# A change to a kernel

A Trainium2 kernel in raw Bass. Each change is traced through the code before it is run; then its result is given, and at the end why.

## The inputs

From the reference program:

~~~python
D_MODEL = 1024
BATCH = 1
SEQ = 128
DEPTH = 1
DEC_BATCH = 1
DEC_SEQ = 256
PAST_LEN = 128
GRID_W = 64
EPS = 1e-6
GLA_HEADS = 4
GLA_DK = 64
GLA_DV = 128
GLA_GATE_RANK = 16
GLA_GATE_NORM = 16.0
GLA_CHUNK = 32
GLA_KEY_W = GLA_HEADS * GLA_DK
GLA_VAL_W = GLA_HEADS * GLA_DV
MLA_HEADS = 4
Q_LORA = 256
KV_LORA = 128
NOPE_DIM = 64
ROPE_DIM = 32
V_DIM = 128
QK_DIM = NOPE_DIM + ROPE_DIM
MLA_OUT_W = MLA_HEADS * V_DIM
ROPE_THETA = 10000.0
ATTN_BLOCK = 128
MIX_W = GLA_VAL_W + MLA_OUT_W
IN_WIDTHS = (GLA_KEY_W, GLA_KEY_W, GLA_VAL_W, GLA_VAL_W, GLA_GATE_RANK, GLA_GATE_RANK, Q_LORA, KV_LORA, ROPE_DIM)
D_IN = sum(IN_WIDTHS)
N_EXPERTS = 64
TOP_K = 8
N_GROUPS = 8
TOPK_GROUPS = 4
D_EXPERT = 256
ROUTED_SCALE = 2.5
MOE_BLOCK = 128
kernel_name = 'hybrid_gla_mla_moe_diffusion_step'
~~~

The reference program's inputs, by name, type and shape:

~~~text
x_prompt: float32 [1, 128, 1024]
x_sample: float32 [1, 256, 1024]
c: float32 [1, 1024]
state_gla_fwd: float32 [1, 1, 4, 64, 128]
state_gla_bwd: float32 [1, 1, 4, 64, 128]
cache_mla_ckv: float32 [1, 1, 128, 128]
cache_mla_krope: float32 [1, 1, 128, 32]
c_ctx: float32 [1024]
w_ada: float32 [1, 1024, 6144]
b_ada: float32 [1, 6144]
g_norm1: float32 [1, 1024]
g_norm2: float32 [1, 1024]
w_in: float32 [1, 1024, 1984]
w_gk_fwd: float32 [1, 16, 256]
b_gk_fwd: float32 [1, 256]
w_gk_bwd: float32 [1, 16, 256]
b_gk_bwd: float32 [1, 256]
g_gla_out: float32 [1, 128]
g_q_lora: float32 [1, 256]
w_uq: float32 [1, 256, 384]
g_kv_lora: float32 [1, 128]
w_ukv: float32 [1, 128, 768]
g_qk_q: float32 [1, 96]
g_qk_k: float32 [1, 96]
w_out: float32 [1, 1024, 1024]
w_router: float32 [1, 1024, 64]
b_router: float32 [1, 64]
w_exp_gate: float32 [1, 64, 1024, 256]
w_exp_up: float32 [1, 64, 1024, 256]
w_exp_down: float32 [1, 64, 256, 1024]
w_sh_gate: float32 [1, 1024, 256]
w_sh_up: float32 [1, 1024, 256]
w_sh_down: float32 [1, 256, 1024]
~~~

## The kernel

This version passes the check below. Parts that the changes do not touch are left out, as marked.

~~~python
from contextlib import ExitStack
import numpy as np
import concourse.bass as bass
from concourse import mybir
F32 = mybir.dt.float32
F32R = mybir.dt.float32r
BF16 = mybir.dt.bfloat16
I32 = mybir.dt.int32
ALU = mybir.AluOpType
ACT = mybir.ActivationFunctionType
AX = mybir.AxisListType
P = 128
D = 1024
NC = D // P
NT = 3
TOK = NT * P
EPS = 1e-6
# ... lines 18 to 21 left out
NE, NG, TOPG, TOPK, DE = 64, 8, 4, 8, 256
SCALE_OUT = 2.5
# ... lines 24 to 28 left out
QPU = P // QTR
PAIR = 2 * P
WIDE = 14
NMAIN = NE // 2
# ... lines 33 to 35 left out
NJOB = NE + NOVER
QMAIN, QOVER = NMAIN * QPU, 2 * NOVER
GCOL = 2 * QPU + 2
def shape_constants():
    i = np.arange(P)
    ident = np.eye(P, dtype=np.float32)
    before = (i[:, None] <= i[None, :]).astype(np.float32)
    after = (i[:, None] >= i[None, :]).astype(np.float32)
# ... lines 44 to 58 left out
    unit, quarter = np.arange(NMAIN)[:, None], np.arange(QPU)[None, :]
    first = quarter < np.where(unit < WIDE, 3, 2)
    rankof = np.broadcast_to(np.where(first, unit, NE - 1 - unit).reshape(1, -1), (P, QMAIN))
    turned = np.array([0, 2, 1, 0])[None, :]
    within = np.where(unit < WIDE, turned, quarter % 2).reshape(1, -1)
# ... lines 64 to 94 left out
def build(nc, A, O):
    ctx = ExitStack()
    with ctx:
# ... lines 98 to 104 left out
        x_sb = at("x_sb", 10, [P, NT, D])
# ... lines 106 to 113 left out
        mixed = at("mixed", 34, [P, NT, D])
# ... lines 115 to 129 left out
        w_out = at("w_out", 124, [P, NC, D])
# ... lines 131 to 138 left out
        ada2 = [at("ada2a", 156, [P, 2 * D]), at("ada2b", 179, [P, 2 * D])]
# ... lines 140 to 148 left out
        sq = at("sq", 42, [P, D])
# ... lines 150 to 163 left out
        def sm(*shape):
            n = int(np.prod(shape))
            a = small[:, small_used[0]:small_used[0] + n]
            small_used[0] += n
            if len(shape) == 2:
                a = a.rearrange("p (a b) -> p a b", b=shape[1])
            if len(shape) == 3:
                a = a.rearrange("p (a b c) -> p a b c", b=shape[1], c=shape[2])
            return a
# ... lines 173 to 176 left out
        silu_c = sm(NC, 2)
        cexp = sm(2, NC)
        ss1 = sm(NT)
        v1 = sm(NT)
        r1 = sm(NT)
        t1 = sm(NT)
        modc = sm(2 * NC, 2)
        scale1 = sm(NC, 2)
# ... lines 185 to 187 left out
        ss2, v2, r2, t2 = sm(2, NT), sm(2, NT), sm(2, NT), sm(2, NT)
        ssk, vk, rk, tk = sm(4, MH), sm(4, MH), sm(4, MH), sm(4, MH)
        ssq, vq, rq, tq = sm(NT, MH), sm(NT, MH), sm(NT, MH), sm(NT, MH)
        sso, vo, ro, to = sm(NT, MH), sm(NT, MH), sm(NT, MH), sm(NT, MH)
        nmax, psum_p, rden = sm(NT, MH), sm(NT, MH), sm(NT, MH)
        gsm = sm(3, 12)
        gex = sm(3, 12)
        gtot = sm(2, NT)
        gqs = at("gqs", 9.0, [P, QK])
        ps = ctx.enter_context(nc.psum_tensor("ps", [P, 8, 512], F32))
        names = ("consts_in x_in cols_in w_mla_in w_qk_in w_v_in w_g_in w_u_in cache_in state_in brow_in bank0_zero modrow_zero "
                 "w_out_in silu_ready mod1_sb modT_done xn_ready h_ready xT_done xT_sb proj_done proj_sb "
                 "ada1_used misc_done misc_sb rn_in rn_ln rn_out cqn_ready ckv_ready gate_e gate_l gate_d "
                 "decay_ready qe_ready kend_ready smp_ready krope_ready key_ready qry_ready max_ready prob_ready "
                 "silu_g mix_ready ada2_done ada2_sb dve_chain act_chain pool_chain out_done zero_ready w_mla2_in w_qk2_in mod_cols mod_out gt1_in nm_in x10_in wo_done wo_sb hr_done hr_sb "
                 "mix_done lr_sb").split()
        S = {n: sem(n) for n in names}
        ada1_in = [sem(f"ada1_in{k}") for k in range(NC)]
        ada2_in = [sem(f"ada2_in{k}") for k in range(2)]
        gt1 = at("gt1", 164, [P, 2, D])
        add2 = at("add2", 172, [P, 2, D])
        mul2 = [at("mul2p", 16, [P, D]), at("mul2s", 180, [P, D])]
        xtmp = at("xtmp", 118, [P, D])
        w_router = at("w_router", 122, [P, NC, NE])
        x1 = at("x1", 46, [P, NT, D])
        sq3 = at("sq3", 186, [P, D])
        h2 = at("h2", 34, [P, NT, D])
        h2T = at("h2T", 62, [P, NC, TOK])
        xg = at("xg", 10, [P, 2, D])
        slot_row = at("slot_row", 18, [P, 2], I32)
        w_shgu = at("w_shgu", 94, [P, 2, NC, DE])
        w_shd = at("w_shd", 174, [P, 2, D])
# ... lines 220 to 222 left out
        acc = at("acc", 34, [P, NT, D])
# ... lines 224 to 226 left out
        jobs = at("jobs", 9.5, [1, NJOB + 2], I32)
# ... lines 228 to 230 left out
        raw_dn = [[at(f"raw_dn{k}{j}", 142 + 16 * k + 8 * j, [P, 2, D]) for j in range(2)] for k in range(2)]
        xs = at("xs", 46, [P, NC, PAIR])
        ys = at("ys", 54, [P, 2, D], F32R)
# ... lines 234 to 245 left out
        x1b = at("x1b", 10, [P, NT, D])
        gt2 = at("gt2", 22, [P, 2, D])
        h2_dram = nc.dram_tensor("h2_spill", [TOK, D], F32, kind="Internal").ap()
        x1_dram = nc.dram_tensor("x1_spill", [P, NT, D], F32, kind="Internal").ap()
        mod_dram = nc.dram_tensor("mod_spill", [4, 2, D], F32, kind="Internal").ap()
# ... lines 251 to 261 left out
        score, select, weight, picked = (rtile(NT, NE) for _ in range(4))
        top2 = rtile(NT * NG, 8)
        gscore, grank, gmask = rtile(NT, NG), rtile(NT, NG), rtile(NT, NG)
        gcmp, gcmp2 = rtile(NT, NG, NG), rtile(NT, NG, NG)
        top8 = rtile(NT, 8)
        wsum = rtile(NT)
        posp = rtile(NT, NE)
        ncol = rtile(2)
        rank, wide, narrow, cap, excess, ntile, base, end, pcount = (rtile(1) for _ in range(9))
        kcmp, ownm = rtile(NE), rtile(QMAIN)
        cmpc = rtile(TOK // SLOT)
        owner, owner2, offs = rtile(NOVER), rtile(NOVER), rtile(NOVER)
        poT, gaT = rtile(NT, P), rtile(NT, P)
        pcmp = rtile(NOVER // 4)
        slots = sm(4)
        gtok, gslot = slots[:, 0:2], slots[:, 2:4]
        next_slots = sm(4)
        gtmp = sm(2, 2 * QPU)
        maskb = rtb[:, 0:3 * NE].rearrange("p (t e) -> p t e", e=NE)
# ... lines 281 to 289 stand in the diff
        xg_in = [sem(f"xg_in{k}") for k in range(2)]
        gu_in = [sem(f"gu_in{k}") for k in range(2)]
        dn_in = [sem(f"dn_in{k}") for k in range(2)]
        block = ctx.enter_context(nc.Block())
        lat = [(0, 0), (1, 1), (1, 2)]
        misc = (["lrT"] + [f"z{k}" for k in range(4)] + ["ckvT", "cqT0", "cqT1"]
                + [f"kv{t}{n}" for t in range(4) for n in range(2)] + [f"qm{t}" for t in range(NT)]
                + [f"keyT{h}" for h in range(MH)] + [f"qryT{h}" for h in range(MH)]
                + ["A00", "A01", "kendT0", "kendT1", "U0", "U1", "p0T", "o0"] + [f"p1T{h}" for h in range(MH)]
                + ["A10", "A11", "pv0", "pv1", "o1", "mT00", "mT01"] + [f"p2T{h}" for h in range(MH)]
                + ["A20", "A21", "pv2", "mT10", "mT11", "o2", "mT20", "mT21"]
                + ["pos", "key", "tabR", "tabP", "tabG", "tabJ", "tabK", "start", "overR", "overJ", "overK"])
        misc_no = {n: k for k, n in enumerate(misc)}
        proj = ([f"mla{t}" for t in range(NT)] + [f"qk{k}" for k in range(4)] + [f"v{t}" for t in range(NT)]
                + [f"g{t}" for t in range(NT)] + ["s0"] + [f"s{t}{h}" for t in (1, 2) for h in range(MH)])
        proj_no = {n: k for k, n in enumerate(proj)}
        wo = [f"wo{t}{n}" for t in range(NT) for n in range(2)] + [f"sg{t}" for t in range(NT)]
# ... lines 307 to 309 left out
        hr_no = {n: k for k, n in enumerate(hr)}
# ... lines 311 to 317 left out
        def hbank(n, w=512):
            return ps[:, hr_no[n] % 2, 0:w]
        combos = [(0, 0), (1, 0), (0, 1), (1, 2)]
        @block.sync
        def _(sp):
# ... lines 323 to 328 left out
            w_ada = rows_pc(A["w_ada"][0], 6 * D)
            w_in = A["w_in"][0].rearrange("(c p) n -> p c n", p=P)
            low, high = slice(0, NC // 2), slice(NC // 2, NC)
            for h in range(2):
                for c in range(NC):
                    if h:
                        sp.wait_ge(S["ada1_used"], c + 1)
                    cols_ = w_ada[:, c, 0:2 * D].rearrange("p (j n) -> p j n", j=2)[:, :, h * 512:(h + 1) * 512]
# ... lines 337 to 352 left out
            bias = A["b_ada"][0:1, 2 * D:].rearrange("a (j n m) -> a j n m", n=4, m=512)
# ... lines 354 to 358 left out
            for k in range(NADA):
# ... lines 360 to 362 left out
                sp.dma_start(ada2[k % 2][:], w_ada[:, c, (2 + 2 * j) * D:(4 + 2 * j) * D]).then_inc(ada2_in[k % 2], 16)
# ... lines 364 to 371 left out
            load(w_out[:], rows_pc(A["w_out"][0], D), "w_out_in")
# ... lines 373 to 378 left out
            load(x1[:, 0, :], A["x_prompt"][0], "x10_in")
# ... lines 380 to 382 left out
            for s in range(2):
                load(add2[:, s], mod_dram[1, s:s + 1].partition_broadcast(P), "nm_in")
                load(mul2[s][:], mod_dram[2, s:s + 1].partition_broadcast(P), "nm_in")
            sp.wait_ge(S["misc_sb"], misc_no["U1"] + 1)
            for d, name in ((0, "new_fwd"), (1, "new_bwd")):
                sp.dma_start(O[name][0, 0].rearrange("(b h) k v -> (h k) b v", h=2), state1[:, d]).then_inc(S["out_done"], 16)
            sp.wait_ge(S["misc_done"], misc_no["pv2"] + 1)
            sp.dma_start(x1[:, 1:3, :], A["x_sample"][0].rearrange("(t p) d -> p t d", p=P)).then_inc(S["x1_in"], 16)
            sp.wait_ge(S["misc_done"], misc_no["o2"] + 1)
            sp.wait_ge(S["out_done"], 64)
            sp.dma_start(w_router[:], rows_pc(A["w_router"][0], NE)).then_inc(S["w_router_in"], 16)
            def load_gu(half, experts, js=(0, 1)):
                for j in js:
                    e = experts[j]
                    sp.dma_start(raw_gu[half][j][:, 0], gate_of(e)).then_inc(gu_in[half], 16)
                    sp.dma_start(raw_gu[half][j][:, 1], up_of(e)).then_inc(gu_in[half], 16)
            def load_dn(half, experts):
                for j, e in enumerate(experts):
                    sp.dma_start(raw_dn[half][j][:], down_of(e)).then_inc(dn_in[half], 16)
            def gate_of(e):
                return A["w_exp_gate"][0, e].rearrange("(p c) n -> p c n", c=NC)
            def up_of(e):
# ... lines 405 to 413 stand in the diff
            for t in range(NT):
                sp.wait_ge(S["x1_ready"], t + 1)
                sp.dma_start(x1_dram[:, t], x1[:, t]).then_inc(S["x1_out"], 16)
                sp.wait_ge(S["h2_ready"], t + 1)
# ... lines 418 to 425 stand in the diff
            load_gu(0, first, (1,))
            sp.wait_ge(S["begun"], 1)
            load_gu(1, second)
            load_dn(1, second)
            sp.wait_ge(S["tables_ready"], 1)
            n_pairs = sp.value_load(jobs[0:1, NJOB:NJOB + 1], min_val=NMAIN // 2, max_val=NUNIT // 2)
            with sp.Fori(0, n_pairs - 1) as p:
                for half in range(2):
                    u = 2 * p + half
                    experts = experts_of(u + 2)
                    sp.wait_ge(S["up_done"], u + 1)
                    load_gu(half, experts)
                    sp.wait_ge(S["y_done"], 2 * u + 4)
                    load_dn(half, experts)
            sp.wait_ge(S["xt_done"], 4 * n_pairs)
            sp.wait_ge(S["x1_out"], 16 * NT)
            sp.dma_start(x1b[:], x1_dram).then_inc(S["tail_in"], 16)
            for s in range(2):
                sp.dma_start(gt2[:, s], mod_dram[3, s:s + 1].partition_broadcast(P)).then_inc(S["tail_in"], 16)
            for t in range(NT):
                sp.wait_ge(S["y_ready"], t + 1)
                dst = O["y_prompt"][0] if t == 0 else O["y_sample"][0, (t - 1) * P:t * P]
                sp.dma_start(dst, x1b[:, t]).then_inc(S["y_out"], 16)
            sp.wait_ge(S["y_out"], 16 * NT)
            sp.wait_ge(S["out_done"], 64)
        @block.tensor
        def _(pe):
            def mm(out, l, r, first, last):
                return nc.tensor.matmul(out, l, r, start=first, stop=last)
# ... lines 455 to 525 left out
            first, second = range(NC // 2), range(NC // 2, NC)
            pe.wait_ge(S["mod1_sb"], 1)
            token_rows("mla0", 0, w_mla, first)
# ... lines 529 to 531 left out
            token_rows("mla1", 1, w_mla, first)
            for c in range(3, 6):
                ada1_piece(1, c)
            token_rows("mla2", 2, w_mla, first)
# ... lines 536 to 539 left out
            qk_rows(0, first)
# ... lines 541 to 620 left out
            def gla_scores(t):
                o = [open_misc(f"A{t}{par}") for par in range(2)]
                last = [None, None]
                for hh in range(2):
                    for d in range(2):
                        for par in range(2):
                            r = slice(par * GDK, (par + 1) * GDK)
# ... lines 628 to 699 left out
            def out_half(t, n, cs=range(NC)):
                k = wo_no[f"wo{t}{n}"]
                if cs[0] == 0:
# ... lines 703 to 705 left out
                    elif k < 3:
# ... lines 707 to 714 left out
            def open_hr(n):
                k = hr_no[n]
                if k < 2:
                    pe.wait_ge(S["proj_sb"], len(proj))
                else:
                    pe.wait_ge(S["hr_sb"], k - 1)
                return hbank(n)
            def h2_t(t):
                pe.wait_ge(S["h2_ready"], t + 1)
                for n in range(2):
                    o = open_hr(f"h{t}{n}")
                    for c in range(4):
                        last = nc.tensor.transpose(o[:, c * P:(c + 1) * P], h2[:, t, 4 * n + c::NC], ident)
                    last.then_inc(S["hr_done"], 1)
            def router(t):
                pe.wait_ge(S["w_router_in"], 16)
                pe.wait_ge(S["hr_sb"], hr_no[f"h{t}1"] + 1)
                o = open_hr(f"r{t}")[:, 0:NE]
                for c in range(NC):
                    last = mm(o, h2T[:, c, t * P:(t + 1) * P], w_router[:, c, :], c == 0, c == NC - 1)
                last.then_inc(S["hr_done"], 1)
            def shared_up(t, cs=range(NC)):
                if cs[0] == 0:
                    pe.wait_ge(S["shgu_in"], 32)
                    pe.wait_ge(S["wo_sb"], wo_no[f"sg{t}"] - 2)
                o = wbank(f"sg{t}")
                for c in cs:
                    last = mm(o, h2T[:, c, t * P:(t + 1) * P], w_shgu[:, :, c, :], c == 0, c == NC - 1)
                if cs[-1] == NC - 1:
                    last.then_inc(S["wo_done"], 1)
            def shared_turn(t):
# ... lines 746 to 749 left out
                last.then_inc(S["hr_done"], 1)
            def shared_down(t):
                pe.wait_ge(S["shd_in"], 16)
                pe.wait_ge(S["hr_sb"], hr_no[f"sa{t}"] + 1)
                for n in range(2):
# ... lines 755 to 757 left out
                    last.then_inc(S["hr_done"], 1)
# ... lines 759 to 762 left out
            pe.wait_ge(S["w_out_in"], 16)
            out_half(0, 0)
            prob_t(2)
            gla_scores(2)
            out_half(0, 1)
            prob_v(2)
            mixed_t(1)
            gla_out(2)
            out_half(1, 0)
            mixed_t(2)
            out_half(1, 1, range(5))
            h2_t(0)
            out_half(1, 1, range(5, NC))
            router(0)
            out_half(2, 0, range(5))
            h2_t(1)
            out_half(2, 0, range(5, NC))
# ... lines 780 to 789 stand in the diff
                        g = gmov[:, t, first + k, :] if isinstance(first, int) else gmov[:, t, bass.ds(first + k, 1), :].rearrange("p a b -> p (a b)")
                        last = mm(ps[:, 3, PAIR + k * GCOL:PAIR + (k + 1) * GCOL], pick[:, t, k * P:(k + 1) * P], g, t == 0, t == NT - 1)
                last.then_inc(S["gates_done"], 1)
            pe.wait_ge(S["mask_ready"], 1)
            pe.wait_ge(S["late_in"], 16)
            o = open_misc("pos")
            for t in range(NT):
                for b in range(t + 1):
                    last = mm(o[:, t * NE:(t + 1) * NE], strictb if b == t else onesb, maskb[:, b, :], b == 0, b == t)
            last.then_inc(S["misc_done"], 1)
            o = open_misc("key")
            for t in range(NT):
                mm(o[0:NE, 0:NE], slotsb, maskb[:, t, :], t == 0, False)
            mm(o[0:NE, 0:NE], ones[0:1, 0:NE], lc("minus")[0:1], False, True)
# ... lines 804 to 810 stand in the diff
               ownm[0:NE].rearrange("e (u q) -> e u q", q=QPU)[:, :, 0::QPU - 1], True, True).then_inc(S["misc_done"], 1)
            pe.wait_ge(S["misc_sb"], misc_no["pos"] + 1)
            for n, z in (("tabP", posp), ("tabG", weight)):
                o = open_misc(n)
                for t in range(NT):
# ... lines 816 to 822 stand in the diff
                for t in range(NT):
                    last = mm(o[:, t * QMAIN:(t + 1) * QMAIN], z[0:NE, t, :], ownm[0:NE], True, True)
                last.then_inc(S["misc_done"], 1)
            pe.wait_ge(S["cnt_sb"], 1)
            o = open_misc("start")
            mm(o[0:NE, 0:1], strict[0:NE, 0:NE], ntile[0:NE], True, True).then_inc(S["misc_done"], 1)
            shared_turn(1)
            shared_turn(2)
            shared_down(0)
            pe.wait_ge(S["pick_ready"], 1)
            gate_slots(0)
            shared_down(1)
            pe.wait_ge(S["owner_ready"], 1)
            o = open_misc("overR")
            mm(o[0:1, 0:NOVER], lc("percol")[0:NE], owner[0:NE], True, True)
            mm(o[0:1, NOVER:NOVER + 1], ntile[0:NE], ones[0:NE, 0:1], True, True).then_inc(S["misc_done"], 1)
            halves = owner[0:NE].unsqueeze(2).to_broadcast([NE, NOVER, 2])
            o = open_misc("overJ")
            for t in range(NT):
                w = o[:, t * QOVER:(t + 1) * QOVER].rearrange("p (j h) -> p j h", h=2)
                mm(w, poT[0:NE, t, :], halves, True, False)
                last = mm(w, ones[0:NE], offs[0:NE].unsqueeze(2).to_broadcast([NE, NOVER, 2]), False, True)
# ... lines 845 to 850 left out
            def tokens_t(half, n):
                for c in range(4):
                    last = nc.tensor.transpose(ps[:, 4 + 2 * half + n, c * P:(c + 1) * P], xg[:, half, 4 * n + c::NC], ident)
                last.then_inc(S["xt_done"], 1)
# ... lines 855 to 868 left out
            def turn(p, half, more):
# ... lines 870 to 872 left out
                if half == 1:
                    pe.wait_ge(S["next_ready"], p + 2 if more else p + 1)
# ... lines 875 to 887 left out
            def scatter(p, half, ks):
# ... lines 889 to 892 left out
                for k in ks:
                    if half or k > 3:
                        pe.wait_ge(S["acc_done"], 6 * i + k - 3)
                    elif end:
                        pe.wait_ge(S["acc_done"], 12 * final + 9 + k)
                    elif k == 2:
                        pe.wait_ge(S["xs_act"], 2 * p + 2)
                    elif k == 3:
# ... lines 901 to 908 left out
            pe.wait_ge(S["hr_sb"], len(hr))
            pe.wait_ge(S["wo_sb"], len(wo))
            pe.wait_ge(S["misc_sb"], len(misc))
            pe.sem_inc(S["turned"], 1)
            pe.sem_inc(S["y_done"], 2)
# ... lines 914 to 917 left out
            pe.wait_ge(S["zeroed"], 2)
            n_pairs = pe.value_load(jobs[0:1, NJOB:NJOB + 1], min_val=NMAIN // 2, max_val=NUNIT // 2)
            final = pe.value_load(jobs[0:1, NJOB + 1:NJOB + 2], min_val=NMAIN // 2 - 1, max_val=NUNIT // 2 - 1)
# ... lines 921 to 949 left out
        def _(act):
            chain = [0]
            def own(i):
                chain[0] += 1
                i.then_inc(S["act_chain"], 1)
                act.wait_ge(S["act_chain"], chain[0])
            roots = [0]
            def root(v, t, r):
                roots[0] += 1
                act.wait_ge(S["rn_in"], roots[0])
# ... lines 960 to 972 left out
            for t in range(NT):
                i = nc.scalar.activation(sq[:, 0:D], x_sb[:, t, :], ACT.Square, accum_out=ss1[:, t:t + 1])
                own(i)
            act.sem_inc(S["rn_ln"], 1)
# ... lines 977 to 985 left out
            for t in range(NT):
                own(nc.scalar.activation(sq[:, 0:QL], mla[:, t, 0:QL], ACT.Square, accum_out=ss2[:, 0, t:t + 1]))
                own(nc.scalar.activation(sq[:, 0:KL], mla[:, t, QL:QL + KL], ACT.Square, accum_out=ss2[:, 1, t:t + 1]))
            act.sem_inc(S["rn_ln"], 1)
# ... lines 990 to 1012 left out
            act.wait_ge(S["max_ready"], 1)
            for h in range(MH):
                i = nc.scalar.activation(prob0[:, h, :], pbank("s0")[:, h * P:(h + 1) * P], ACT.Exp,
                                         bias=nmax[:, 0, h:h + 1], accum_out=psum_p[:, 0, h:h + 1])
                i.then_inc(S["prob_ready"], 1)
            act.wait_ge(S["prob_ready"], MH)
            act.sem_inc(S["proj_sb"], 1)
            for t in (1, 2):
                if t == 2:
                    act.wait_ge(S["misc_done"], misc_no["p1T3"] + 1)
                for h in range(MH):
                    act.wait_ge(S["max_ready"], 1 + (t - 1) * MH + h + 1)
                    nc.scalar.activation(prob[:, h, :], pbank(f"s{t}{h}", TOK), ACT.Exp,
                                         bias=nmax[:, t, h:h + 1], accum_out=psum_p[:, t, h:h + 1])\
                        .then_inc(S["prob_ready"], 1)
                    act.wait_ge(S["prob_ready"], MH + (t - 1) * MH + h + 1)
                    act.sem_inc(S["proj_sb"], 1)
# ... lines 1030 to 1041 stand in the diff
            def scores_take(t):
                act.wait_ge(S["hr_done"], hr_no[f"r{t}"] + 1)
                nc.scalar.activation(score[:, t, :], hbank(f"r{t}", NE), ACT.Exp, scale=-1.0).then_inc(S["score_ready"], 1)
                act.wait_ge(S["score_ready"], t + 1)
                act.sem_inc(S["hr_sb"], 1)
            def shared_silu(t):
                if t:
                    act.wait_ge(S["sh_a_ready"], t)
                act.wait_ge(S["wo_done"], wo_no[f"sg{t}"] + 1)
                nc.scalar.activation(sh_sil[:], wbank(f"sg{t}")[:, 0:DE], ACT.Silu).then_inc(S["sh_sil_ready"], 1)
            def shared_turned(t):
                act.wait_ge(S["hr_done"], hr_no[f"sa{t}"] + 1)
                nc.scalar.copy(sh_aT[t][:].rearrange("p f j -> p (f j)"), hbank(f"sa{t}", 2 * P)).then_inc(S["hr_sb"], 1)
            def shared_out(t):
                act.wait_ge(S["h2_out"], 16 * NT)
                for n in range(2):
                    act.wait_ge(S["hr_done"], hr_no[f"sd{t}{n}"] + 1)
                    nc.scalar.copy(acc[:, t, n * 512:(n + 1) * 512], hbank(f"sd{t}{n}")).then_inc(S["hr_sb"], 1)
            norm2(0)
            h2_take(0)
            norm2(1)
            scores_take(0)
            h2_take(1)
# ... lines 1065 to 1070 stand in the diff
            shared_turned(0)
            shared_silu(2)
            shared_turned(1)
            shared_turned(2)
            shared_out(0)
            shared_out(1)
            shared_out(2)
            def silu(p, half):
                u = 2 * p + half
                act.wait_ge(S["up_done"], u + 1)
                act.wait_ge(S["gated"], u + 1)
                nc.scalar.activation(sil[:], ps[:, 0, 0:DE], ACT.Silu).then_inc(S["silu_done"], 1)
            def take_turned(p, half):
                u = 2 * p + half
                act.wait_ge(S["turned"], u + 2)
                act.wait_ge(S["y_done"], 2 * u + 2)
                nc.scalar.copy(ast[:].rearrange("p f s -> p (f s)"), ps[:, 3, 0:2 * P]).then_inc(S["ast_ready"], 1)
# ... lines 1088 to 1093 left out
            def tokens(p, half):
                act.wait_ge(S["xt_done"], 4 * p + 2 * half + 1)
                nc.scalar.copy(xs[:, 0:4, half * P:(half + 1) * P], ps[:, 4 + 2 * half, :].rearrange("p (c s) -> p c s", c=4))\
                    .then_inc(S["xs_act"], 1)
            act.wait_ge(S["shared_done"], 1)
            act.sem_inc(S["ast_ready"], 1)
# ... lines 1100 to 1102 left out
            act.wait_ge(S["zeroed"], 2)
            n_pairs = act.value_load(jobs[0:1, NJOB:NJOB + 1], min_val=NMAIN // 2, max_val=NUNIT // 2)
            final = act.value_load(jobs[0:1, NJOB + 1:NJOB + 2], min_val=NMAIN // 2 - 1, max_val=NUNIT // 2 - 1)
# ... lines 1106 to 1121 left out
        def _(dve):
            V = nc.vector
            chain = [0]
            def own(i):
                chain[0] += 1
                i.then_inc(S["dve_chain"], 1)
                dve.wait_ge(S["dve_chain"], chain[0])
# ... lines 1129 to 1160 left out
            V.tensor_scalar(v1, ss1, 1.0 / D, EPS, ALU.mult, ALU.add).then_inc(S["rn_in"], 1)
# ... lines 1162 to 1165 left out
            for h in range(2):
# ... lines 1167 to 1171 left out
                for j in range(2):
                    i = V.tensor_tensor(modc[:, j * NC + a:j * NC + b], turned[:, :, j],
                                        bcol[:, j, a:b].unsqueeze(2).to_broadcast([P, 4, 2]), ALU.add)
                own(i)
                own(V.scalar_tensor_tensor(scale1[:, a:b], modc[:, NC + a:NC + b, :], 1.0, g1col[:, a:b].unsqueeze(2).to_broadcast([P, 4, 2]),
                                           ALU.add, ALU.mult))
                dve.sem_inc(S["mod_cols"], 1)
# ... lines 1179 to 1185 left out
            own(V.tensor_scalar(v2[:, 0, :], ss2[:, 0, :], 1.0 / QL, EPS, ALU.mult, ALU.add))
            V.tensor_scalar(v2[:, 1, :], ss2[:, 1, :], 1.0 / KL, EPS, ALU.mult, ALU.add).then_inc(S["rn_in"], 1)
            dve.wait_ge(S["rn_in"], 2)
# ... lines 1189 to 1220 left out
            V.tensor_copy(gsm[:, 2, :].unsqueeze(2), seg_p[:, :, P - 1:P]).then_inc(S["gate_e"], 1)
# ... lines 1222 to 1224 left out
            V.tensor_copy(gsm[:, 0, 0:6].unsqueeze(2), seg_p[:, 0:6, mid:mid + 1])
            V.tensor_tensor(gsm[:, 0, 6:12].unsqueeze(2), seg_p[:, 6:12, mid:mid + 1], gsm[:, 2, 6:12].unsqueeze(2), ALU.add)
            V.tensor_tensor(gsm[:, 1, 0:6].unsqueeze(2), seg_p[:, 0:6, P - 1:P], seg_p[:, 0:6, mid:mid + 1], ALU.subtract)
            V.tensor_scalar(gsm[:, 1, 6:12].unsqueeze(2), seg_p[:, 6:12, mid:mid + 1], -1.0, None, ALU.mult)
            V.tensor_tensor(seg_m, seg_p, seg_p[:, :, mid:mid + 1].to_broadcast([P, 12, P]), ALU.subtract)\
# ... lines 1230 to 1245 left out
            def qk_norm(z, n, ss, v, t, r, gain, first):
# ... lines 1247 to 1250 left out
                V.tensor_scalar(v, ss, 1.0 / QK, EPS, ALU.mult, ALU.add).then_inc(S["rn_in"], 1)
                root(v, t, r)
                own(V.tensor_tensor(w, w, r.rearrange("p t h -> p (t h)").unsqueeze(2).to_broadcast([P, n * MH, QK]), ALU.mult))
                own(V.tensor_tensor(w, w, gain.unsqueeze(1).to_broadcast([P, n * MH, QK]), ALU.mult))
                for k in range(2):
                    rot = z[:, 1 + k, :, NOPE:]
                    c = tc("cos")[:, k * ROPE:(k + 1) * ROPE].unsqueeze(1).to_broadcast([P, MH, ROPE])
# ... lines 1258 to 1263 left out
                    for half in range(2):
                        last = V.tensor_tensor(b4[:, :, :, half, :], r4[:, :, :, 1 - half, :],
                                               s[:, :, half, :].unsqueeze(1).to_broadcast([P, MH, 2, ROPE // 4]), ALU.mult)
# ... lines 1267 to 1270 left out
            dve.sem_inc(S["key_ready"], 1)
            qk_norm(qry, NT, ssq, vq, tq, rq, gqs[:], False)
            dve.sem_inc(S["qry_ready"], 1)
# ... lines 1274 to 1284 left out
            for d in range(2):
                near = 1 if d == 0 else 2
                for b in range(2):
                    for hh in range(2):
                        r = slice(hh * GDK, (hh + 1) * GDK)
# ... lines 1290 to 1305 left out
            def gla_masks(t):
# ... lines 1307 to 1309 left out
                for par in range(2):
                    i = take(f"A{t}{par}").rearrange("p (a d j) -> p a d j", a=2, d=2)
                    masks = tconst[:, TCW["before"][0]:TCW["before"][0] + 2 * P].rearrange("p (d j) -> p d j", d=2)
                    freed(V.tensor_tensor(attn[:, par], i, masks.unsqueeze(1).to_broadcast([P, 2, 2, P]), ALU.mult))
# ... lines 1314 to 1322 left out
            def pv_take(t):
# ... lines 1324 to 1326 left out
                freed(V.tensor_tensor(mixed[:, t, 512:].rearrange("p (h w) -> p h w", h=MH), i,
                                      rden[:, t, :].unsqueeze(2).to_broadcast([P, MH, VD]), ALU.mult))
            def mix_a(t):
# ... lines 1330 to 1332 left out
                V.tensor_scalar(vo[:, t], sso[:, t], 1.0 / GDV, EPS, ALU.mult, ALU.add).then_inc(S["rn_in"], 1)
            def mix_b(t):
# ... lines 1335 to 1338 left out
                own(V.tensor_tensor(og, og, ro[:, t, :].unsqueeze(2).to_broadcast([P, GH, GDV]), ALU.mult))
# ... lines 1340 to 1357 left out
            def far_state(d):
                near, far = (1, 2) if d == 0 else (2, 1)
                for b in range(2):
                    own(V.scalar_tensor_tensor(state1[:, 2 + d, b, :], state0[:, d, b, :], g(2, d, b, near), state1[:, 2 + d, b, :],
                                               ALU.mult, ALU.add))
                    for hh in range(2):
                        r = slice(hh * GDK, (hh + 1) * GDK)
# ... lines 1365 to 1375 left out
            gla_take(1)
            mixed_take(0)
            mix_a(1)
            prob_take(2)
            gla_masks(2)
            mix_b(1)
            pv_take(2)
            mixed_take(1)
            gla_take(2)
            mix_a(2)
            def residual(t, ns=range(2)):
                s = min(t, 1)
                for n in ns:
                    h = slice(n * 512, (n + 1) * 512)
                    dve.wait_ge(S["wo_done"], wo_no[f"wo{t}{n}"] + 1)
                    V.tensor_tensor(xtmp[:, h], wbank(f"wo{t}{n}"), gt1[:, s, h], ALU.mult).then_inc(S["wo_sb"], 1)
                    dve.wait_ge(S["wo_sb"], wo_no[f"wo{t}{n}"] + 1)
# ... lines 1393 to 1404 stand in the diff
            dve.wait_ge(S["gt1_in"], 32)
            dve.wait_ge(S["out_done"], 64)
            residual(0, (0,))
            mix_b(2)
            residual(0, (1,))
            dve.wait_ge(S["nm_in"], 64)
            norm2(0)
            mixed_take(2)
            dve.wait_ge(S["x1_in"], 16)
            residual(1)
            def route(a, b):
                n = b - a
                dve.wait_ge(S["score_ready"], b)
                own(V.tensor_scalar(score[:, a:b], score[:, a:b], 1.0, None, ALU.add))
                own(V.reciprocal(score[:, a:b], score[:, a:b]))
                own(V.tensor_tensor(select[:, a:b], score[:, a:b], row("b_router").unsqueeze(1).to_broadcast([P, n, NE]), ALU.add))
                for k in range(a * NG, b * NG):
                    last = V.max(top2[:, k, :], select[:, k // NG, k % NG * 8:k % NG * 8 + 8])
                own(last)
                g = slice(a * NG, b * NG)
                gs = gscore.rearrange("p t g -> p (t g)")[:, g]
                own(V.tensor_tensor(gs.unsqueeze(2), top2[:, g, 0:1], top2[:, g, 1:2], ALU.add))
                other = gscore[:, a:b].unsqueeze(2).to_broadcast([P, n, NG, NG])
                self_ = gscore[:, a:b].unsqueeze(3).to_broadcast([P, n, NG, NG])
# ... lines 1429 to 1431 left out
                own(V.tensor_tensor(tie, tie, tc("earlier").unsqueeze(1).to_broadcast([P, n, NG * NG]), ALU.mult))
                own(V.tensor_tensor(gcmp[:, a:b], gcmp[:, a:b], gcmp2[:, a:b], ALU.add))
                gr = grank.rearrange("p t g -> p (t g)")[:, g]
                own(V.tensor_reduce(gr, gcmp[:, a:b].rearrange("p t g h -> p (t g) h"), AX.X, ALU.add))
                gm = gmask.rearrange("p t g -> p (t g)")[:, g]
                own(V.tensor_scalar(gm, gr, float(TOPG), 1.0, ALU.is_lt, ALU.subtract))
                s3 = select[:, a:b].rearrange("p t (g e) -> p (t g) e", e=8)
                own(V.scalar_tensor_tensor(s3, gm.unsqueeze(2).to_broadcast([P, n * NG, 8]), 1e30, s3, ALU.mult, ALU.add))
                for t in range(a, b):
                    last = V.max(top8[:, t, :], select[:, t, :])
                own(last)
                for t in range(a, b):
                    last = V.match_replace(picked[:, t, :], top8[:, t, :], select[:, t, :], 2e30)
                own(last)
                own(V.tensor_scalar(picked[:, a:b], picked[:, a:b], 1e30, None, ALU.is_ge))
                last = V.tensor_copy(maskb[:, a:b], picked[:, a:b])
                if b == NT:
# ... lines 1449 to 1454 stand in the diff
                own(V.scalar_tensor_tensor(weight[:, a:b], weight[:, a:b], SCALE_OUT,
                                           wsum[:, a:b].unsqueeze(2).to_broadcast([P, n, NE]), ALU.mult, ALU.mult))
            norm2(1)
            V.tensor_copy(strictb, strict)
            V.tensor_copy(onesb, ones)
            V.tensor_scalar(slotsb, ones[:, 0:NE], float(NE), None, ALU.mult)
# ... lines 1461 to 1470 stand in the diff
                dve.wait_ge(S["sh_sil_ready"], t + 1)
# ... lines 1472 to 1478 stand in the diff
            own(V.tensor_copy(ncol[0:NE], i[0:NE, NE:NE + 2]))
            freed(V.tensor_scalar(kcmp[0:NE], i[0:NE, 0:NE], ncol[0:NE, 0:1], None, ALU.is_gt))
# ... lines 1481 to 1490 stand in the diff
            freed(V.tensor_copy(gaT[0:NE].rearrange("p t j -> p (t j)"), i[0:NE, 0:TOK]))
            V.tensor_scalar(wide[0:NE], rank[0:NE], float(WIDE), float(QTR), ALU.is_lt, ALU.mult)
            own(V.tensor_scalar(narrow[0:NE], rank[0:NE], float(NE - WIDE), float(QTR), ALU.is_ge, ALU.mult))
            own(V.scalar_tensor_tensor(cap[0:NE], wide[0:NE], float(SLOT), narrow[0:NE], ALU.add, ALU.subtract))
            own(V.tensor_tensor(excess[0:NE], ncol[0:NE, 1:2], cap[0:NE], ALU.subtract))
            own(V.tensor_scalar(cmpc[0:NE], lc("step")[0:NE], excess[0:NE], None, ALU.is_lt))
            V.tensor_reduce(ntile[0:NE], cmpc[0:NE], AX.X, ALU.add).then_inc(S["cnt_sb"], 1)
            dve.wait_ge(S["cnt_sb"], 1)
            shared_act(1)
            shared_act(2)
            i = take("tabJ")
            off = lc("qoff").unsqueeze(1)
            freed(V.scalar_tensor_tensor(posq[:, :, 0:QMAIN], i[:, 0:NT * QMAIN].rearrange("p (t j) -> p t j", t=NT), -1.0,
                                         off[:, :, 0:QMAIN].to_broadcast([P, NT, QMAIN]), ALU.add, ALU.subtract))
            def gates(i, a, b):
                i = i[:, 0:NT * (b - a) * QPU].rearrange("p (t u j) -> p t u j", t=NT, j=QPU)
                own(V.tensor_copy(gmov[:, :, a:b, 0:QPU], i))
                freed(V.tensor_tensor(gmov[:, :, a:b, QPU:2 * QPU], i, gmov[:].bitcast(F32)[:, :, a:b, 0:QPU], ALU.subtract))
            V.memset(gmov[:, :, 0:NUNIT, 2 * QPU + 1:].bitcast(F32), 0.0)
            V.tensor_copy(gmov[:, :, 0:NUNIT, 2 * QPU:2 * QPU + 1], number.unsqueeze(2).unsqueeze(3).to_broadcast([P, NT, NUNIT, 1]))
            gates(take("tabK"), 0, NMAIN)
            def picks(p):
                cols_ = posq[:, :, bass.ds(p * 2 * QPU, 2 * QPU)] if not isinstance(p, int) else posq[:, :, 0:2 * QPU]
                V.tensor_tensor(pick[:].rearrange("p t (j s) -> p t j s", s=QTR),
                                slotrow.rearrange("p (j s) -> p j s", s=QTR).unsqueeze(1).to_broadcast([P, NT, 2 * QPU, QTR]),
                                cols_.unsqueeze(3).to_broadcast([P, NT, 2 * QPU, QTR]), ALU.is_equal).then_inc(S["pick_ready"], 1)
            def gate_slots(p):
                dve.wait_ge(S["gates_done"], p + 1)
                o = ps[:, 3, PAIR:PAIR + 2 * GCOL].rearrange("p (k g) -> p k g", k=2)
                V.tensor_scalar(slot_row[:].unsqueeze(2), o[:, :, 2 * QPU:2 * QPU + 1], -1.0, float(TOK), ALU.mult, ALU.add).then_inc(S["row_ready"], 1)
                V.tensor_copy(next_slots[:, 0:2].unsqueeze(2), o[:, :, 2 * QPU:2 * QPU + 1])
                V.tensor_tensor(gtmp, o[:, :, 0:2 * QPU], mine.unsqueeze(1).to_broadcast([P, 2, 2 * QPU]), ALU.mult).then_inc(S["gtmp_ready"], 1)
                dve.wait_ge(S["gtmp_ready"], p + 1)
                V.tensor_reduce(next_slots[:, 2:4], gtmp, AX.X, ALU.add).then_inc(S["next_ready"], 1)
# ... lines 1525 to 1538 left out
            own(V.tensor_copy(jobs[0:1, NE:NJOB], i[0:1, 0:NOVER]))
# ... lines 1540 to 1542 left out
            own(V.tensor_scalar(jobs[0:1, NJOB:NJOB + 1], pcount[0:1], float(NMAIN // 2), None, ALU.add))
            own(V.tensor_scalar(jobs[0:1, NJOB + 1:NJOB + 2], pcount[0:1], float(NMAIN // 2 - 1), None, ALU.add))
            i = take("overJ")
            V.memset(posq[:, :, QMAIN + QOVER:], -1.0)
            freed(V.scalar_tensor_tensor(posq[:, :, QMAIN:QMAIN + QOVER], i[:, 0:NT * QOVER].rearrange("p (t j) -> p t j", t=NT), -1.0,
                                         off[:, :, QMAIN:].to_broadcast([P, NT, QOVER]), ALU.add, ALU.subtract))
# ... lines 1549 to 1551 left out
            dve.sem_inc(S["tables_ready"], 1)
            dve.wait_ge(S["misc_sb"], len(misc))
            dve.sem_inc(S["shared_done"], 1)
            dve.wait_ge(S["x1_out"], 16 * NT)
            V.memset(place[:].bitcast(F32), 0.0).then_inc(S["zeroed"], 1)
            V.memset(ys[:].bitcast(F32), 0.0).then_inc(S["zeroed"], 1)
            def take_slots(p):
                dve.wait_ge(S["next_ready"], p + 1)
# ... lines 1560 to 1563 left out
            def tokens(p, half):
                dve.wait_ge(S["xt_done"], 4 * p + 2 * half + 2)
# ... lines 1566 to 1573 left out
            def low_y(p, half):
                u = 2 * p + half
                for n in range(2):
                    dve.wait_ge(S["yh_done"], 2 * u + n + 1)
                    h = slice(n * 512, (n + 1) * 512)
# ... lines 1579 to 1585 left out
            dve.sem_inc(S["gated"], 1)
            dve.sem_inc(S["yl_done"], 2)
# ... lines 1588 to 1590 left out
            dve.sem_inc(S["place_ready"], 1)
            places(0)
            dve.wait_ge(S["hr_sb"], len(hr))
            n_pairs = dve.value_load(jobs[0:1, NJOB:NJOB + 1], min_val=NMAIN // 2, max_val=NUNIT // 2)
            final = dve.value_load(jobs[0:1, NJOB + 1:NJOB + 2], min_val=NMAIN // 2 - 1, max_val=NUNIT // 2 - 1)
# ... lines 1596 to 1620 left out
            dve.wait_ge(S["tail_in"], 48)
            for t in range(NT):
                own(V.tensor_tensor(acc[:, t], acc[:, t], gt2[:, min(t, 1)], ALU.mult))
                V.tensor_tensor(x1b[:, t], x1b[:, t], acc[:, t], ALU.add).then_inc(S["y_ready"], 1)
        @block.gpsimd
        def _(pool):
# ... lines 1627 to 1635 left out
            for t in range(4):
                i = G.tensor_copy(key[:, t, :, NOPE:], krope[:, t, :].unsqueeze(1).to_broadcast([P, MH, ROPE]))
                i.then_inc(S["pool_chain"], 1)
            pool.wait_ge(S["pool_chain"], NT + 4)
            pool.sem_inc(S["krope_ready"], 1)
            pool.wait_ge(S["qe_ready"], 1)
            G.memset(stateP[:], 0.0).then_inc(S["zero_ready"], 1)
            for t in range(NT):
                pool.wait_ge(S["proj_sb"], proj_no[f"g{t}"] + 1)
                gw = g_sb[:, t, :].rearrange("p (h w) -> p h w", h=GH)
                G.tensor_tensor(gw, gw, row("g_gla_out").unsqueeze(1).to_broadcast([P, GH, GDV]), ALU.mult)\
                    .then_inc(S["mix_ready"], 1)
            def gather(p):
                pool.wait_ge(S["row_ready"], p + 1)
                pool.sem_inc(S["row_taken"], 1)
# ... lines 1651 to 1654 left out
            pool.wait_ge(S["h2_out"], 16 * NT)
# ... lines 1656 to 1658 left out
            pool.sem_inc(S["begun"], 1)
            pool.wait_ge(S["tables_ready"], 1)
            final = pool.value_load(jobs[0:1, NJOB + 1:NJOB + 2], min_val=NMAIN // 2 - 1, max_val=NUNIT // 2 - 1)
            with pool.Fori(0, final) as p:
                pool.wait_ge(S["xt_done"], 4 * p + 4)
                gather(p + 1)
_OUTS = [("y_prompt", (1, P, D)), ("y_sample", (1, 2 * P, D)), ("new_fwd", (1, 1, GH, GDK, GDV)),
# ... lines 1666 to 1669 left out
def kernel(**inputs):
# ... lines 1671 to 1678 left out
    arrays["c_cols"] = _np.ascontiguousarray(_np.concatenate(
        [pc(a["c_ctx"]), pc(a["c"][0]), cp(a["g_norm1"][0]), cp(a["b_ada"][0, 0:D]), cp(a["b_ada"][0, D:2 * D]),
# ... lines 1681 to 1699 left out
~~~

## The check

Each version is built for the chip and then run in the instruction-level simulator with its race detector on. The run must end, and the outputs must be finite and agree with the reference within bounds. A version can fail by a data race, a semaphore race, a deadlock, NaN or inf, wrong values, a read of memory that it has not written, or a refusal by the build. The simulator fills memory that was never written with NaN and refuses most reads of bytes that still belong to an earlier tile.

## Change 1, to the kernel above

~~~diff
--- before.py
+++ after.py
@@ -281,9 +281,10 @@
         strictb, onesb = rtb[:, 3 * NE:3 * NE + P], rtb[:, 3 * NE + P:3 * NE + 2 * P]
         slotsb, countb = rtb[:, 3 * NE + 2 * P:4 * NE + 2 * P], rtb[:, 4 * NE + 2 * P:]
         ss3, v3, r3, t3 = sm(NT), sm(NT), sm(NT), sm(NT)
+        ssa, va = sm(1), sm(1)
         names2 = ("x1_in w_router_in shgu_in shd_in late_in x1_out x1_ready sq_done h2_ready "
                  "score_ready mask_ready cnt_sb ownm_ready owner_ready jobs_ready tables_ready sh_sil_ready sh_a_ready "
-                 "begun h2_out row_ready row_taken xt_done next_ready shared_done zeroed tail_in y_ready y_out "
+                 "begun h21_taken x1_half sq_half xm_ready h2_out row_ready row_taken xt_done next_ready shared_done zeroed tail_in y_ready y_out "
                  "pick_ready gtmp_ready xs_act xs_dve gates_done slots_done place_ready up_done silu_done gated "
                  "turned ast_ready y_done yh_done yl_done scat_done acc_done").split()
         S.update({n: sem(n) for n in names2})
@@ -405,9 +406,9 @@
                 return A["w_exp_up"][0, e].rearrange("(p c) n -> p c n", c=NC)
             def down_of(e):
                 return A["w_exp_down"][0, e].rearrange("(p c) n -> p c n", c=2)
-            def experts_of(unit):
+            def experts_of(unit, js=(0, 1)):
                 return [sp.value_load(jobs[0:1, bass.ds(unit * 2 + j, 1)] if not isinstance(unit, int)
-                                      else jobs[0:1, unit * 2 + j:unit * 2 + j + 1], min_val=0, max_val=NE - 1) for j in range(2)]
+                                      else jobs[0:1, unit * 2 + j:unit * 2 + j + 1], min_val=0, max_val=NE - 1) for j in js]
             sp.dma_start(w_shgu[:, 0], rows_pc(A["w_sh_gate"][0], DE)).then_inc(S["shgu_in"], 16)
             sp.dma_start(w_shgu[:, 1], rows_pc(A["w_sh_up"][0], DE)).then_inc(S["shgu_in"], 16)
             sp.dma_start(late[:], A["c_late"]).then_inc(S["late_in"], 16)
@@ -418,8 +419,9 @@
                 sp.dma_start(h2_dram[t * P:(t + 1) * P], h2[:, t]).then_inc(S["h2_out"], 16)
             sp.dma_start(w_shd[:], A["w_sh_down"][0].rearrange("(p c) n -> p c n", c=2)).then_inc(S["shd_in"], 16)
             sp.wait_ge(S["jobs_ready"], 1)
-            first = experts_of(0)
+            first = experts_of(0, (0,))
             load_gu(0, first, (0,))
+            first += experts_of(0, (1,))
             load_dn(0, first)
             second = experts_of(1)
             sp.wait_ge(S["wo_done"], wo_no["sg2"] + 1)
@@ -780,10 +782,11 @@
             out_half(2, 1, range(2))
             router(1)
             out_half(2, 1, range(2, NC))
-            shared_up(0)
+            shared_up(0, range(6))
             h2_t(2)
+            shared_up(0, range(6, NC))
             router(2)
-            shared_up(1)
+            shared_up(1, range(6))
             def gate_slots(first):
                 for k in range(2):
                     for t in range(NT):
@@ -804,7 +807,7 @@
             for t in range(NT):
                 mm(o[0:NE, NE:NE + 2], maskb[:, t, :], countb, t == 0, False)
             mm(o[0:NE, NE:NE + 2], lc("minus")[0:1], ident[0:1, 0:2], False, True).then_inc(S["misc_done"], 1)
-            shared_up(2, range(2))
+            shared_up(1, range(6, NC))
             pe.wait_ge(S["ownm_ready"], 1)
             o = open_misc("tabR")
             mm(o[0:1, 0:NE].rearrange("p (u j) -> p u j", j=2), lc("percol")[0:NE],
@@ -816,7 +819,7 @@
                     last = nc.tensor.transpose(o[0:NE, t * P:(t + 1) * P], z[:, t, :], ident)
                 last.then_inc(S["misc_done"], 1)
             shared_turn(0)
-            shared_up(2, range(2, NC))
+            shared_up(2)
             pe.wait_ge(S["misc_sb"], misc_no["tabG"] + 1)
             for n, z in (("tabJ", poT), ("tabK", gaT)):
                 o = open_misc(n)
@@ -1030,12 +1033,16 @@
                 root(vo[:, t - 1], to[:, t - 1], ro[:, t - 1])
             root(vo[:, 2], to[:, 2], ro[:, 2])
             def norm2(t):
+                if t == 2:
+                    act.wait_ge(S["x1_half"], 1)
+                    nc.scalar.activation(sq3[:, 0:512], x1[:, t, 0:512], ACT.Square, accum_out=ssa).then_inc(S["sq_half"], 1)
+                h = slice(512 if t == 2 else 0, D)
                 act.wait_ge(S["x1_ready"], t + 1)
-                nc.scalar.activation(sq3[:], x1[:, t], ACT.Square, accum_out=ss3[:, t:t + 1]).then_inc(S["sq_done"], 1)
+                nc.scalar.activation(sq3[:, h], x1[:, t, h], ACT.Square, accum_out=ss3[:, t:t + 1]).then_inc(S["sq_done"], 1)
                 act.wait_ge(S["sq_done"], t + 1)
                 root(v3[:, t:t + 1], t3[:, t:t + 1], r3[:, t:t + 1])
             def h2_take(t):
-                for n in range(2):
+                for n in range(1 if t == 2 else 2):
                     act.wait_ge(S["hr_done"], hr_no[f"h{t}{n}"] + 1)
                     nc.scalar.copy(h2T[:, 4 * n:4 * n + 4, t * P:(t + 1) * P],
                                    hbank(f"h{t}{n}").rearrange("p (c j) -> p c j", c=4)).then_inc(S["hr_sb"], 1)
@@ -1065,6 +1072,9 @@
             scores_take(1)
             norm2(2)
             h2_take(2)
+            act.wait_ge(S["hr_sb"], hr_no["h20"] + 1)
+            act.wait_ge(S["h21_taken"], 1)
+            act.sem_inc(S["hr_sb"], 1)
             scores_take(2)
             shared_silu(0)
             shared_silu(1)
@@ -1393,12 +1403,26 @@
                     last = V.tensor_tensor(x1[:, t, h], x1[:, t, h], xtmp[:, h], ALU.add)
                     if n:
                         last.then_inc(S["x1_ready"], 1)
+                        if t == 2:
+                            dve.wait_ge(S["x1_ready"], t + 1)
+                    elif t == 2:
+                        last.then_inc(S["x1_half"], 1)
+                        dve.wait_ge(S["x1_half"], 1)
+                    if t == 2:
+                        V.tensor_tensor(h2[:, t, h], x1[:, t, h], mul2[s][:, h], ALU.mult).then_inc(S["xm_ready"], 1)
             def norm2(t):
                 s = min(t, 1)
                 r = r3[:, t:t + 1]
+                if t == 2:
+                    dve.wait_ge(S["sq_half"], 1)
+                    own(V.tensor_scalar(va, ssa, 1.0 / D, EPS, ALU.mult, ALU.add))
                 dve.wait_ge(S["sq_done"], t + 1)
-                V.tensor_scalar(v3[:, t:t + 1], ss3[:, t:t + 1], 1.0 / D, EPS, ALU.mult, ALU.add).then_inc(S["rn_in"], 1)
+                V.tensor_scalar(v3[:, t:t + 1], ss3[:, t:t + 1], 1.0 / D, va if t == 2 else EPS, ALU.mult, ALU.add).then_inc(S["rn_in"], 1)
                 root(v3[:, t:t + 1], t3[:, t:t + 1], r)
+                if t == 2:
+                    dve.wait_ge(S["xm_ready"], 2)
+                    V.scalar_tensor_tensor(h2[:, t], h2[:, t], r, add2[:, s], ALU.mult, ALU.add).then_inc(S["h2_ready"], 1)
+                    return
                 own(V.scalar_tensor_tensor(h2[:, t], x1[:, t], r, mul2[s][:], ALU.mult, ALU.mult))
                 V.tensor_tensor(h2[:, t], h2[:, t], add2[:, s], ALU.add).then_inc(S["h2_ready"], 1)
             dve.wait_ge(S["x10_in"], 16)
@@ -1449,6 +1473,10 @@
                     last.then_inc(S["mask_ready"], 1)
                 else:
                     own(last)
+            def weights(a, b):
+                n = b - a
+                if b == NT:
+                    dve.wait_ge(S["mask_ready"], 1)
                 own(V.tensor_tensor(weight[:, a:b], score[:, a:b], picked[:, a:b], ALU.mult))
                 own(V.tensor_reduce(wsum[:, a:b], weight[:, a:b], AX.X, ALU.add))
                 own(V.reciprocal(wsum[:, a:b], wsum[:, a:b]))
@@ -1461,10 +1489,14 @@
             V.memset(countb[:, 0:1], float(NE))
             V.memset(countb[:, 1:2], 1.0)
             route(0, 1)
+            weights(0, 1)
             residual(2, (0,))
             route(1, 2)
             residual(2, (1,))
             norm2(2)
+            weights(1, 2)
+            dve.wait_ge(S["hr_done"], hr_no["h21"] + 1)
+            V.tensor_copy(h2T[:, 4:8, 2 * P:3 * P], hbank("h21").rearrange("p (c j) -> p c j", c=4)).then_inc(S["h21_taken"], 1)
             dve.wait_ge(S["late_in"], 16)
             route(2, NT)
             def shared_act(t):
@@ -1472,7 +1504,6 @@
                 V.tensor_tensor(sh_a[t][:], wbank(f"sg{t}")[:, DE:], sh_sil[:], ALU.mult).then_inc(S["wo_sb"], 1)
                 dve.wait_ge(S["wo_sb"], wo_no[f"sg{t}"] + 1)
                 dve.sem_inc(S["sh_a_ready"], 1)
-            shared_act(0)
             i = take("pos")
             freed(V.scalar_tensor_tensor(posp, i[:, 0:NT * NE].rearrange("p (t e) -> p t e", t=NT), 1.0, picked, ALU.add, ALU.mult))
             i = take("key")
@@ -1481,10 +1512,12 @@
             dve.wait_ge(S["misc_sb"], misc_no["key"] + 1)
             own(V.tensor_reduce(rank[0:NE], kcmp[0:NE], AX.X, ALU.add))
             V.tensor_scalar(ownm[0:NE], lc("rankof")[0:NE], rank[0:NE], None, ALU.is_equal).then_inc(S["ownm_ready"], 1)
+            weights(2, NT)
             i = take("tabR")
             freed(V.tensor_copy(jobs[0:1, 0:NE], i[0:1, 0:NE]))
             dve.wait_ge(S["misc_sb"], misc_no["tabR"] + 1)
             dve.sem_inc(S["jobs_ready"], 1)
+            shared_act(0)
             i = take("tabP")
             freed(V.tensor_copy(poT[0:NE].rearrange("p t j -> p (t j)"), i[0:NE, 0:TOK]))
             i = take("tabG")
~~~

### Trace

1. Hunks in order.
   - Tables: two one-column scratch values `ssa`, `va`, and four semaphores `h21_taken x1_half sq_half xm_ready`.
   - Sync: `experts_of` takes `js`; `first` is built in two parts.
   - PE: `shared_up(0)` is split 6+2 around `h2_t(2)`. `shared_up(1)` is split 6+2 around `pos`/`key`. `shared_up(2)` becomes whole, after `shared_turn(0)`.
   - ACT: `norm2(2)` squares in two halves. `h2_take(2)` takes only `h20`, then increments `hr_sb` on behalf of DVE.
   - DVE: `residual(2)` premultiplies into `h2`; `norm2(2)` seeds with `va`; `weights` is cut out of `route`; DVE copies bank `h21`; `weights(2, NT)` moves behind `ownm_ready`; `shared_act(0)` moves behind `jobs_ready`.

2. Sync list. `first = experts_of(0, (0,))` has length 1, and `load_gu(0, first, (0,))` indexes only 0. After `first +=` the length is 2, before `load_dn(0, first)` enumerates it and `load_gu(0, first, (1,))` reads index 1. Closed by the `+=` line.

3. Does the early write of `h2[:, 2]` hit live bytes? `h2` and `mixed` both start at 34, so row 2 covers 42 to 46. The first write is in `residual(2, (0,))`, after `wo_done` reaches `wo_no["wo20"] + 1` = 5. PE issues `mixed_t(2)` ahead of `out_half(2, 0, ...)`, and the Trainium skill's TensorE page states that matmuls complete in program order. The transposes of `mixed[:, 2]` are therefore over.

4. Same-engine reads in `residual(2)`. For n=0 the add increments `x1_half`, and DVE waits for 1 before reading `x1[:, 2, 0:512]`. For n=1 it waits for `x1_ready` ≥ 3, following tiles 0 and 1. Both products increment `xm_ready`, and `dve.wait_ge(S["xm_ready"], 2)` precedes the in-place `scalar_tensor_tensor`. The vector page warns that back-to-back DVE operations need such waits; each one is present.

5. `mul2s` at 180 to 184 and `add2` at 172 to 180 overlap `w_shd` at 174 to 182. Can that DMA arrive early? It is queued after the loop whose last trip waits `h2_ready` ≥ 3. That increment belongs to the instruction reading `add2`, behind the waited `xm_ready`. No overlap in time.

6. The split norm. ACT squares columns 0:512 into `ssa` after `x1_half`, then 512:1024 into `ss3[:, 2:3]` after `x1_ready` 3. The `sq3` halves are disjoint. DVE waits `sq_half` ≥ 1, forms `va = ssa/D + EPS` under `own`, waits `sq_done` ≥ 3, then computes `ss3/D + va`. The sum is algebraically the full mean plus EPS. `va` is a legal [P, 1] scalar beside an fp32 immediate. `root` still sees one `rn_in` increment.

7. Bank `h21`. By PE order h00, h01, r0, h10, h11, r1, h20, h21, r2 take numbers 0 to 8 (the `hr` list itself is left out). `h20` is in bank 0 and `h21` in bank 1, so ACT and DVE read different banks. ACT waits `hr_sb` ≥ 7, then `h21_taken` ≥ 1, then increments to 8. `router(2)` waits `hr_sb` ≥ 8, which covers DVE's write of `h2T[:, 4:8, 256:384]` transitively. Both increments come from ACT, ordered by the wait for 7, so no semaphore race appears.

8. Can that loop lock? DVE waits `hr_done` for `h21` after issuing `h2_ready` 3. PE reaches `h2_t(2)` through `shared_up(0, range(6))`, which needs `wo_sb` ≥ 4, given by `residual(1)`. `shared_up(1)` needs 5 and `shared_up(2)` needs 6, both from `residual(2)`. No cycle.

9. Split accumulations. `shared_up(0)` and `(1)` pause after c=5 and resume with `start` false. The intervening matmuls go to `hr` and `misc` outputs, and the other opened `sg` tile has another number. `wo_done` fires only when `cs[-1] == NC - 1`, in the order sg0, sg1, sg2.

10. `shared_act(0)` later: PE gets through tabR, tabP, tabG, then waits in `shared_turn(0)`. DVE frees tabR, increments `jobs_ready`, and needs `sh_sil_ready` 1, which ACT gives after `scores_take(2)` and sg0. `shared_silu(1)` then waits `sh_a_ready` 1. Nothing circular.

11. `weights` operands. For tiles 0 and 1 the mask copy is under `own`; for tile 2 `mask_ready` is waited, and `picked` and `score` were finished under `own`. Inputs are ready.

12. Who reads `weight[:, 2]`, and what orders that read? PE does it in `for n, z in (("tabP", posp), ("tabG", weight))`, transposing `z[:, t, :]`. Its printed guard is `pe.wait_ge(S["misc_sb"], misc_no["pos"] + 1)`. In the old code every weight was completed under `own` before `take("pos")`, so that count implied the weights were written.

13. The new DVE order is `pos` freed, `key` freed, rank, `ownm_ready`, `weights(2, NT)`, then `take("tabR")`. Thus `misc_sb` = pos+1, and even key+1, can be reached, and `ownm_ready` can be 1, while `weight[:, 2]` is unwritten. PE then performs tabR and tabP. None of its printed waits concerns `weights(2, NT)`.

14. Could bank reuse in `open_misc("tabG")` order it? Its body is left out. tabG is pos+4. With two rotating banks it would need tabR freed, which follows the completed weights; with three it would need only `key` freed, which does not. The printed counts hint at more than two: two banks for `hr` and three for `wo` (`- 2` in its wait, `k < 3`) leave three of eight. PE also opens `start` with only `cnt_sb` waited, while tabJ and tabK are still unfreed, which suits a deeper rotation. This is not proof.

15. Timing if the bank does not order it. From `ownm_ready`, DVE needs four chained small operations on tile 2, each with a wait. PE needs two small matmuls and three transposes before the first tabG transpose, and the third reads tile 2. The two streams overlap closely, and nothing printed orders them.

16. Weighing. The halved norm, the `h21` handover and the moved shared work all close on printed waits. The open place is the tabG transpose of `weight[:, 2]` against DVE's write: its former guard at pos+1 no longer covers the moved block, and only an unseen bank rotation could. The forecast is an unordered DVE write and PE read of SBUF, reported as a data race ahead of any wrong routing weights. A two-bank rotation would make it pass.

Verdict before the run: it fails with a data race (chance of passing: 42 in 100).

### Result

The version failed with a data race.

~~~text
RaceCondition: Single-core race (core 0)
READ(rt_125) without proper synchronization with prior op WRITE(rt_125) which is DVE instruction #369, but this READ is only synchronized with DVE instructions through #368.
Prior Instruction I-3370 : DVE TensorTensor wait:S[mask_ready]>=1 out=[dt.float32@rt_125_set+512:[[3072, 128], [1, 64]]] in=[dt.float32@rt_125_set+128:[[3072, 128], [1, 64]], dt.float32@rt_125_set+704:[[3072, 128], [1, 64]]] op=AluOpType.mult  update:S[dve_chain]++1
Current Instruction I-1343 :  PE Matmult out=[dt.float32@ps_set+3840:[[4096, 64], [1, 128]]] in=[dt.float32@keep_49_set:[[640, 128], [1, 128]], dt.float32@rt_125_set+512:[[3072, 128], [1, 64]]] start_tensor_calc=True stop_tensor_calc=True is_transpose=True tile_size=(128, 64) tile_position=(0, 0)  update:S[misc_done]++1
~~~

## Trying a fix

Steps 12 to 15 found this. `rt_125_set+512` is `weight[:, 2]`, written by I-3370, DVE #369; the tabG transpose I-1343 is covered only through #368. It needs a wait following `weights(2, NT)`: freeing tabR supplies one and spares tabP the delay.

~~~diff
--- before.py
+++ after.py
@@ -815,4 +815,6 @@
             pe.wait_ge(S["misc_sb"], misc_no["pos"] + 1)
             for n, z in (("tabP", posp), ("tabG", weight)):
+                if n == "tabG":
+                    pe.wait_ge(S["misc_sb"], misc_no["tabR"] + 1)
                 o = open_misc(n)
                 for t in range(NT):
~~~

DVE frees tabR after every operation of `weights(2, NT)` has been waited for under `own`, so the new count covers all writes of `weight[:, 2]`. PE has already issued tabR, and DVE needs nothing later from PE to free it, so no cycle arises. No count changes. The remaining risk is a hidden second fault: `jobs_ready` now precedes `shared_act(0)`, and expert loads start after it into buffers whose placement is left out. Chance of passing: 77 in 100.

The patched version passed the check.

The run confirms that ordering the `tabG` transposes behind `weights(2, NT)` clears the report; the patched version was not run on a chip. The patch cures the fault. It gives up overlap of `tabG` with DVE's weights and its copy of `tabR`. The forecast's "buffers whose placement is left out" is false in part: `raw_dn` is printed, at `142 + 16 * k + 8 * j`; only `raw_gu` is left out. The body of `freed` is left out too.

## Why change 1 failed

Engines run in parallel, and unsynchronized access to one memory is a real hazard, as the Trainium skill's architecture page states; a wait covers only writes finished before the increment that it counts. Before the change the weights stood in `route`, each step waited under `own` ahead of `take("pos")`, so PE's `pos` count covered them. A chip could transpose unfinished weights into the gates; not run.

The trace in hindsight. The forecast before the first run was right, by the real cause. Steps 12 and 13 decided it, and they hold.

Step 15 is false in one count: "PE needs two small matmuls and three transposes". The printed `tabR` work is one `mm` call, followed by three `tabP` transposes. The finding does not depend on it.

Step 14 left the body of `open_misc` open and said so; the result settles that doubt. Bank reuse did not wait for `tabR` to be freed, which rules out the two-bank case and closes the conditional pass in step 16. Step 7 rests on the left-out `hr` list. The patched version passed with the other hunks in place, but no run tested any of them alone.

To carry over. When a block of writes moves later on its engine, list every reader of what it writes on other engines and queues, and check that each is still ordered after the block's last write, by its own wait or through a chain of waits.
